# A change to a kernel

A Trainium2 kernel in raw Bass. Each change is traced through the code before it is run; then its result is given, and at the end why.

## The inputs

From the reference program:

~~~python
D_MODEL = 1024
BATCH = 1
SEQ = 128
DEPTH = 1
DEC_BATCH = 1
DEC_SEQ = 128
PAST_LEN = 128
GRID_W = 64
N_HEADS = 8
HEAD_K = D_MODEL // N_HEADS
HEAD_V = D_MODEL // N_HEADS
HGRN_K = N_HEADS * HEAD_K
HGRN_V = N_HEADS * HEAD_V
CHUNK = 16
CONV_DIM = D_MODEL // 2
CONV_WIDTH = 31
N_EXPERTS = 64
N_GROUPS = 8
TOPK_GROUPS = 4
TOP_K = 8
EXPERT_FF = 256
SHARED_FF = 256
ROUTED_SCALE = 2.5
N_MOD = 6
EPS = 1e-6
IN_COLS = 3 * HGRN_K + 2 * HGRN_V + 2 * CONV_DIM + 2 * D_MODEL
kernel_name = 'hybrid_hgrn2_conformer_moe_prefix_diffusion'
_drawn_inputs = setup_inputs
def setup_inputs(seed: int = 0) -> dict:
    key = jax.random.key(seed)
    ks = jax.random.split(key, 32)
    def nrm(k, shape, scale):
        return jax.random.normal(k, shape, jnp.float32) * scale
    d = D_MODEL
    return {
        'x_prompt': nrm(ks[0], (BATCH, SEQ, d), 1.0),
        'x_sample': nrm(ks[1], (DEC_BATCH, DEC_SEQ, d), 1.0),
        'state_hgrn': nrm(ks[2], (DEC_BATCH, DEPTH, 2, N_HEADS, HEAD_K, HEAD_V), 0.3),
        'c': nrm(ks[3], (DEC_BATCH, d), 1.0),
        'c_ctx': nrm(ks[4], (d,), 1.0),
        'w_ada': nrm(ks[5], (DEPTH, d, N_MOD * d), 0.5 * d ** -0.5),
        'b_ada': nrm(ks[6], (DEPTH, N_MOD * d), 0.02),
        'norm1_g': 1.0 + nrm(ks[7], (DEPTH, d), 0.02),
        'w_in': nrm(ks[8], (DEPTH, d, IN_COLS), d ** -0.5),
        'hgrn_lb_logits': nrm(ks[9], (DEPTH, 2, HGRN_K), 0.5),
        'hgrn_norm_g': 1.0 + nrm(ks[10], (DEPTH, HGRN_V), 0.02),
        'w_proj_hgrn': nrm(ks[11], (DEPTH, HGRN_V, d), HGRN_V ** -0.5),
        'conv_dw_w': nrm(ks[12], (DEPTH, CONV_WIDTH, CONV_DIM), CONV_WIDTH ** -0.5),
        'conv_dw_b': nrm(ks[13], (DEPTH, CONV_DIM), 0.02),
        'conv_norm_g': 1.0 + nrm(ks[14], (DEPTH, CONV_DIM), 0.02),
        'conv_norm_b': nrm(ks[15], (DEPTH, CONV_DIM), 0.02),
        'w_proj_conv': nrm(ks[16], (DEPTH, CONV_DIM, d), CONV_DIM ** -0.5),
        'w_out': nrm(ks[17], (DEPTH, d, d), d ** -0.5),
        'norm2_g': 1.0 + nrm(ks[18], (DEPTH, d), 0.02),
        'w_router': nrm(ks[19], (DEPTH, d, N_EXPERTS), d ** -0.5),
        'router_bias': nrm(ks[20], (DEPTH, N_EXPERTS), 0.01),
        'w_expert_gate_up': nrm(ks[21], (DEPTH, N_EXPERTS, d, 2 * EXPERT_FF), d ** -0.5),
        'w_expert_down': nrm(ks[22], (DEPTH, N_EXPERTS, EXPERT_FF, d), EXPERT_FF ** -0.5),
        'w_shared_gate_up': nrm(ks[23], (DEPTH, d, 2 * SHARED_FF), d ** -0.5),
        'w_shared_down': nrm(ks[24], (DEPTH, SHARED_FF, d), SHARED_FF ** -0.5),
        'final_norm_g': 1.0 + nrm(ks[25], (d,), 0.02),
    }
def setup_inputs(seed=0):
    import zlib
    import numpy as np
    out = dict(_drawn_inputs(seed))
    spreads = {}
    factors = {'state_hgrn': 8.0,
     'norm1_g': 2.875,
     'hgrn_norm_g': 6.231,
     'conv_dw_b': 19.177,
     'conv_norm_g': 29.614,
     'conv_norm_b': 37.912,
     'final_norm_g': 7.965,
     'norm2_g': 4.464,
     'router_bias': 3.184}
    for name, (base, spread) in spreads.items():
        noise = np.random.default_rng([zlib.crc32(name.encode()), seed]).standard_normal(out[name].shape)
        drawn = base * np.exp(spread * noise) if base else spread * noise
        out[name] = jnp.asarray(drawn.astype(out[name].dtype))
    for name, factor in factors.items():
        out[name] = (out[name] * factor).astype(out[name].dtype)
    return out
~~~

## The kernel

This version passes the check below. Parts that the changes do not touch are left out, as marked.

~~~python
from contextlib import ExitStack
import concourse.bass as bass
from concourse import mybir
from concourse.alu_op_type import AluOpType as ALU
ACT = mybir.ActivationFunctionType
F32 = mybir.dt.float32
F32R = mybir.dt.float32r
I32 = mybir.dt.int32
U32 = mybir.dt.uint32
AX = mybir.AxisListType.X
P = 128
D = 1024
KD = D // P
NS = 2
T = NS * P
H = 8
NE = 64
FF = 256
TOPK = 8
ROUTED_SCALE = 2.5
EPS = 1e-6
CW = 31
CC = 4
PAD = CW // 2
UW = P + 2 * PAD
C = 64
LEVELS = 7
NX = T * TOPK // C
NI = NE + NX
ITERS = NI // 4
MAIN = NE // 4
BIG = 3.0e38
C_ID, C_MASK = 0, P
C_TRI = C_MASK + LEVELS * P
C_TRIE = C_TRI + P
C_IOTA = C_TRIE + NE
C_LT = C_IOTA + C
C_ECOL = C_LT + 64
C_SUM = C_ECOL + 1
C_ALL = C_SUM + NS
R_C, R_BADA, R_G1, R_G2, R_HG, R_LB = 0, 16, 64, 72, 80, 88
R_DWB, R_CNG, R_CNB = 104, 108, 112
R_ALL = 116
Q0, V0, ZF0, ZB0, OG0, U0, GZ0 = 0, 1024, 2048, 3072, 4096, 5120, 6144
M_SH1, M_SC1, M_GT1, M_SH2, M_SC2, M_GT2 = 0, 8, 16, 24, 32, 40
KB = 1024
BASE = 16512
class Own:
    def __init__(self, eng, sem):
        self.eng, self.sem, self.n = eng, sem, 0
    def mark(self, instruction):
        instruction.then_inc(self.sem, 1)
        self.n += 1
        return self.n
    def wait(self, n=None):
        self.eng.wait_ge(self.sem, self.n if n is None else n)
    def step(self, instruction):
        self.mark(instruction)
        self.wait()
def build(nc, A, outs):
    y_prompt, y_sample, new_state = outs
    ctx = ExitStack()
    with ctx:
        def at(name, kb, shape, dt=F32):
            return nc.alloc_sbuf_tensor_at(name, shape, dt, offset=BASE + int(kb * KB))
        def sem(name):
            return ctx.enter_context(nc.semaphore(name))
# ... lines 68 to 70 left out
        att = at("att", 80, [P, 16, P])
        og = at("og", 88, [P, H, T])
        x_t = at("x_t", 96, [P, KD, T])
        h_t = at("h_t", 104, [P, KD, T])
        qk = at("qk", 112, [P, 4, 16 * P])
        xn = at("xn", 128, [P, NS, D])
        fg = at("fg", 144, [P, 2, 16 * P])
        o_t = at("o_t", 144, [P, H, T])
        k_tok = at("k_tok", 152, [P, 16, P])
        x_tok = at("x_tok", 160, [P, NS, D])
        v_tok = at("v_tok", 160, [P, NS, D])
        s0 = at("s0", 168, [P, 16, P])
        upad = at("upad", 176, [P, CC, NS, UW])
        conv = at("conv", 181, [P, CC, T])
        tmp = at("tmp", 185, [P, 2, 512])
        consts = at("consts", 189, [P, C_ALL])
        vec = at("vec", 194.5, [P, P])
        small = at("small", 195, [P, 256])
        ones = at("ones", 196, [P, P])
        dw = at("dw", 196.5, [P, CW, CC])
        rows = at("rows", 197, [P, P])
        rows_dw = at("rows_dw", 198, [P, P])
        s_new = at("s_new", 197, [P, 16, P])
        k_mix = at("k_mix", 197, [P, 16 * P])
        w_r = at("w_r", 181, [P, KD, NE])
        c_pad = at("c_pad", 205, [P, KD, 32])
        b_router = at("b_router", 207, [P, NE])
        mod = at("mod", 207.25, [P, 48, NS])
        w_gu = [at(f"w_gu{i}", 24 * i, [P, KD, 2 * FF]) for i in range(4)]
        w_dn = [at(f"w_dn{i}", 24 * i + 16, [P, 2, D]) for i in range(4)]
        h_hi = at("h_hi", 112, [P, NS, KD, P], F32R)
        h_lo = at("h_lo", 120, [P, NS, KD, P], F32R)
        x1 = at("x1", 128, [P, NS, D])
        g2row = at("g2row", 136, [P, NS, D])
        xg = [at(f"xg{i}", 144 + 4 * i, [P, KD, P]) for i in range(2)]
        sel_p = [at(f"sel_p{i}", 182 + i, [P, NS, P], F32R) for i in range(2)]
        sel_t = [at(f"sel_t{i}", 154 + i, [P, T], F32R) for i in range(2)]
        act_t = at("act_t", 156, [P, 2, P])
        act_r = at("act_r", 157, [P, 2 * P])
        sil = at("sil", 158, [P, 2 * P])
        y_hi = [at(f"y_hi{i}", 160 + 2 * i, [P, 512], F32R) for i in range(2)]
        y_lo = [at(f"y_lo{i}", 164 + 2 * i, [P, 512], F32R) for i in range(2)]
        fin_g = at("fin_g", 168, [P, D])
        pos_i = at("pos_i", 172, [P, NS, NI + 4])
        comb_i = at("comb_i", 173, [P, NS, NI + 4])
        comb_p = [at(f"comb_p{i}", 174 + i / 32, [P, NS, 2]) for i in range(2)]
        w_slot = [at(f"w_slot{i}", 174.125 + i / 32, [P, 1]) for i in range(2)]
        e_row = at("e_row", 174.5, [P, NX + 4], I32)
        act_s = at("act_s", 176, [P, 2, T])
        sil_s = at("sil_s", 178, [P, 2, T])
        w_sg = at("w_sg", 144, [P, KD, 2 * FF])
        w_sd = at("w_sd", 160, [P, 2, D])
        diag2 = at("diag2", 176, [P, T])
        inv2 = at("inv2", 177, [P, T])
        h_full = at("h_full", 96, [P, NS, KD, P])
        fin = at("fin", 96, [P, NS, D])
        fin_sq = at("fin_sq", 112, [P, NS, D])
        rt = at("rt", 197, [P, 2048])
        def pb(name):
            return ctx.enter_context(nc.psum_tensor(name, [P, 512], F32))
        bank = [pb(f"bank{i}") for i in range(8)]
        y_acc = [[bank[4 + 2 * s + h] for h in range(2)] for s in range(NS)]
        ident = consts[:, C_ID:C_ID + P]
        def sm(lo, n):
            return small[:, lo:lo + n]
        csil = sm(0, 16)
        gain1 = sm(16, 16)
        gain2 = sm(32, 16)
        lb = sm(48, 16)
        oml = sm(64, 16)
        csig = sm(80, 16)
        ssq = sm(96, 2)
        rms = sm(98, 2)
        ssq_c = sm(100, 2)
        rms_c = sm(102, 2)
        ssq_o = sm(104, 16)
        rms_o = sm(120, 16)
        mhalf = sm(136, 16)
        ms2 = sm(152, 2)
        rms2 = sm(154, 2)
        ssqf = sm(156, 2)
        rmsf = sm(158, 2)
        nwork = small[0:1, 162:163].bitcast(I32)
        mod_v = mod[:, :, :]
        s_x, s_cst, s_rows, s_s0, s_wr, s_fing = map(sem, ("x_loaded", "consts_loaded", "rows_loaded", "s0_loaded", "router_loaded", "fing_loaded"))
        s_w = [sem(f"ring_loaded{i}") for i in range(4)]
        s_gu = [sem(f"gu_loaded{i}") for i in range(4)]
        s_dn = [sem(f"dn_loaded{i}") for i in range(4)]
        s_init = sem("init_done")
        own_dve, own_act, own_pool = sem("own_dve"), sem("own_act"), sem("own_pool")
        vec_ready, vec_copied = sem("vec_ready"), sem("vec_copied")
        ssq_ready, rms_ready = sem("ssq_ready"), sem("rms_ready")
        s_pad, part_ready, part_copied = sem("pad_zeroed"), sem("ada_partial"), sem("ada_partial_copied")
        c_sig, c_silu = sem("c_sig"), sem("c_silu")
        xt_ready, xt_copied = sem("xt_ready"), sem("xt_copied")
        xn_done = sem("xn_done")
        mod_ready, mod_done = sem("mod_ready"), sem("mod_done")
        proj_ready = sem("proj_ready")
        act_evac, dve_evac = sem("act_evac"), sem("dve_evac")
        u_gated, fk_done, og_sig = sem("u_gated"), sem("fk_done"), sem("og_sig")
        sc_ready, sc_used = sem("scores_ready"), sem("scores_used")
        mix_done = sem("keys_mixed")
        q_done, k_done, tot_done = sem("q_updated"), sem("k_updated"), sem("totals_done")
# ... lines 174 to 185 left out
        hr_lo = sem("h2_lo_done")
        s_sg, s_sd = sem("shared_gate_up_loaded"), sem("shared_down_loaded")
        cnt_ready, nx_done, end_ready, oh_done = map(sem, ("count_ready", "nx_done", "end_ready", "onehot_done"))
        posm_done, pt1_ready, pt1_copied = sem("posm_done"), sem("post_ready"), sem("post_copied")
# ... lines 190 to 193 left out
        t_ready, t_evac = sem("act_t_ready"), sem("act_t_evac")
        dn_ready, hi_ready, y_ready = sem("dn_ready"), sem("y_hi_ready"), sem("y_split_ready")
        loop_done, y_done, x2_done, sqf_done, f_ssq, f_rms, out_done, s_out = map(sem, ("loop_done", "y_done", "x2_done", "x2_squared", "final_ssq", "final_rms", "out_done", "stored"))
        def cols(w, c0):
            return w.rearrange("(k p) c -> p k c", p=P)[:, :, c0:c0 + 512]
# ... lines 199 to 212 left out
        def tile_of(name):
            src = blocks[number[name]][1]
            k, n = src.shape[1], src.shape[2]
            return ring[number[name] % 4][:, 0:k * n].rearrange("p (k c) -> p k c", k=k)
# ... lines 217 to 219 left out
        for name, n, by in ([(f"xt{j}", 1, "act") for j in range(4)] + [(f"h{j}", 1, "dve") for j in range(4)]
                            + [("u1", 2, "act"), ("u2", 2, "act"), ("q0", 2, "act"), ("zf0", 2, "act"), ("zb0", 2, "act"),
                               ("q1", 2, "act"), ("zf1", 2, "act"), ("zb1", 2, "act"), ("v0", 2, "act"), ("v1", 2, "act"),
                               ("og0", 2, "dve"), ("og1", 2, "dve"), ("ga0", 2, "act"), ("ga1", 2, "act"), ("gb0", 2, "act"),
                               ("gb1", 2, "act"), ("pc", 4, "dve"), ("kt", 4, "act"), ("st", 4, "act"), ("ph0", 2, "dve"), ("ph1", 2, "dve"), ("wo0", 2, "dve"), ("wo1", 2, "dve"),
                               ("t1", 4, "act"), ("g2", 4, "act"), ("hr", 4, "act"), ("sg", 1, "act"), ("su", 1, "dve")]):
            for j in range(n):
                if by == "act":
# ... lines 228 to 233 left out
        def fill_bank(name, j=0):
            return bank[fill_no[name, j] % 4]
        def released(eng, name):
            if name[:3] == "ada":
                eng.wait_ge(part_ready, int(name[3:]) + 1)
            else:
                last = {"pc": ("pc", 3)}.get(name, (name, 1))
                eng.wait_ge(proj_ready, fill_no[last] + 1)
        def evacuated(eng, name, j=0):
            eng.wait_ge(fills[fill_no[name, j]][2], fills[fill_no[name, j]][3])
        def filled(eng, name, j=0):
            eng.wait_ge(proj_ready, fill_no[name, j] + 1)
        def query_mix(level, g):
            m = 1 << level
            base = qk[:, 0, g * P:(g + 1) * P]
            dims = [list(base.ap[0]), [2 * m, P // (2 * m)], [16 * P + m, 2]]
            if m > 1:
                dims.append([1, m])
            return bass.AP(base.tensor, base.offset, dims)
        def halves(arr, level):
            m = 1 << level
            return arr.rearrange("p (n h m) -> p n h m", h=2, m=m)
        off = [0]
        def r(n, *shape):
            v = rt[:, off[0]:off[0] + n]
            off[0] += n
            return v
# ... lines 261 to 270 left out
        best = r(16).rearrange("p (s j) -> p s j", s=NS)
        mask = r(NS * NE).rearrange("p (s e) -> p s e", s=NS)
        comb = r(NS * NE).rearrange("p (s e) -> p s e", s=NS)
        wsum = r(2)
        wrec = r(2)
        posm = r(NS * NE).rearrange("p (s e) -> p s e", s=NS)
        nxt = r(4)
        endx = r(2)
        hot = r(NX)
        hot2 = r(NX)
        hotb = r(NX)
        neg = r(P)
        assert off[0] <= 2048
        ecol = consts[:, C_ECOL:C_ECOL + 1]
        iota_x = consts[0:NE, C_IOTA:C_IOTA + NX]
        def loop(eng, pair):
            eng.wait_ge(items_done, 2)
            n = eng.value_load(nwork, min_val=0, max_val=NI)
            with eng.Fori(0, ITERS) as i:
                with eng.If(n > i * 4):
                    for b in range(2):
                        pair(b, i * 2 + b)
        def by_row(x):
            return x.rearrange("(k p) -> k p", p=P)
        loads_small = [(by_row(A["c_ctx"]), rows[R_C:R_C + 8, :]), (by_row(A["c"][0]), rows[R_C + 8:R_C + 16, :]),
                       (by_row(A["b_ada"][0]), rows[R_BADA:R_BADA + 48, :]), (by_row(A["norm1_g"][0]), rows[R_G1:R_G1 + 8, :]),
                       (by_row(A["norm2_g"][0]), rows[R_G2:R_G2 + 8, :]), (by_row(A["hgrn_norm_g"][0]), rows[R_HG:R_HG + 8, :]),
                       (A["hgrn_lb_logits"][0].rearrange("a (k p) -> (a k) p", p=P), rows[R_LB:R_LB + 16, :]),
                       (by_row(A["conv_dw_b"][0]), rows[R_DWB:R_DWB + 4, :]), (by_row(A["conv_norm_g"][0]), rows[R_CNG:R_CNG + 4, :]),
                       (by_row(A["conv_norm_b"][0]), rows[R_CNB:R_CNB + 4, :]),
                       (A["conv_dw_w"][0].rearrange("w (c p) -> (w c) p", p=P), rows_dw[0:CW * CC, :]),
                       (A["router_bias"].broadcast_to([P, NE]), b_router[:, :])]
        block = ctx.enter_context(nc.Block())
        @block.sync
        def _(sp):
            sp.dma_start(consts[:, :], A["consts"]).then_inc(s_cst, 16)
            for x, dst in loads_small[0::2]:
                sp.dma_start(dst, x).then_inc(s_rows, 16)
            for s, name in enumerate(("x_prompt", "x_sample")):
                sp.dma_start(x_tok[:, s, :], A[name][0]).then_inc(s_x, 16)
            for n, (name, src) in enumerate(blocks):
                if n >= 4:
                    released(sp, blocks[n - 4][0])
                sp.dma_start(tile_of(name), src).then_inc(s_w[n % 4], 16)
                if name == "ph1":
                    released(sp, "pc")
                    sp.dma_start(w_r[:, :, :], A["w_router"][0].rearrange("(k p) e -> p k e", p=P)).then_inc(s_wr, 16)
                if name == "v0":
                    sp.dma_start(s0[:, :, :], A["state_hgrn"][0, 0].rearrange("a h k v -> k (a h) v")).then_inc(s_s0, 16)
                if name == "ph1":
                    evacuated(sp, "st", 3)
                    sp.dma_start(w_sd[:, :, :], A["w_shared_down"][0].rearrange("(k p) c -> p k c", p=P)).then_inc(s_sd, 16)
                    sp.dma_start(new_state[0, 0].rearrange("a h k v -> k (a h) v"), s_new[:, :, :]).then_inc(s_state, 16)
                if name == "wo1":
                    released(sp, "ph1")
                    sp.dma_start(w_sg[:, :, :], cols(A["w_shared_gate_up"][0], 0)).then_inc(s_sg, 16)
                    sp.dma_start(fin_g[:, :], A["final_norm_g"].rearrange("(a d) -> a d", a=1).broadcast_to([P, D])).then_inc(s_fing, 16)
            def load(slot, e):
                sp.dma_start(w_gu[slot][:, :, :], gu_src[e]).then_inc(s_gu[slot], 16)
                sp.dma_start(w_dn[slot][:, :, :], dn_src[e]).then_inc(s_dn[slot], 16)
            last = {i: max(n for n in range(len(blocks)) if n % 4 == i) for i in range(4)}
            for slot, over in ((1, (1, 2)), (3, ()), (0, (0, 1)), (2, (3,))):
                for i in over:
                    released(sp, blocks[last[i]][0])
                if slot == 2:
                    released(sp, "wo1")
                if slot == 3:
                    sp.wait_ge(merged, 4)
                load(slot, slot)
            def slots_free(i, b, down):
                if down:
                    sp.wait_ge(dn_ready, i * 4 + (2 * b - 2))
                else:
                    sp.wait_ge(gu_ready, i * 2 + (b - 1))
            with sp.Fori(1, MAIN) as i:
                for b in range(2):
                    slots_free(i, b, False)
                    for slot in (2 * b, 2 * b + 1):
                        sp.dma_start(w_gu[slot][:, :, :], gu_src[i * 4 + slot]).then_inc(s_gu[slot], 16)
                    slots_free(i, b, True)
                    for slot in (2 * b, 2 * b + 1):
                        sp.dma_start(w_dn[slot][:, :, :], dn_src[i * 4 + slot]).then_inc(s_dn[slot], 16)
            sp.wait_ge(items_done, 2)
            n = sp.value_load(nwork, min_val=0, max_val=NI)
            with sp.Fori(MAIN, ITERS) as i:
                with sp.If(n > i * 4):
                    for b in range(2):
                        experts = [sp.value_load(e_row[0:1, bass.ds(i * 4 + (slot - NE), 1)], min_val=0, max_val=NE - 1) for slot in (2 * b, 2 * b + 1)]
                        slots_free(i, b, False)
                        for slot, e in zip((2 * b, 2 * b + 1), experts):
                            sp.dma_start(w_gu[slot][:, :, :], gu_src[bass.ds(e, 1)].rearrange("a p k f -> (a p) k f")).then_inc(s_gu[slot], 16)
                        slots_free(i, b, True)
                        for slot, e in zip((2 * b, 2 * b + 1), experts):
                            sp.dma_start(w_dn[slot][:, :, :], dn_src[bass.ds(e, 1)].rearrange("a p c d -> (a p) c d")).then_inc(s_dn[slot], 16)
            for s, out in enumerate((y_prompt, y_sample)):
                sp.wait_ge(out_done, s + 1)
                sp.dma_start(out[0], fin[:, s, :]).then_inc(s_out, 16)
            sp.wait_ge(s_state, 16)
            sp.wait_ge(s_out, 32)
        @block.gpsimd
        def _(pool):
            own = Own(pool, own_pool)
            def rsqrt(out, in_, n):
                return nc.gpsimd.tensor_tensor(out, in_, mhalf[:, 0:n], ALU.pow)
            nc.gpsimd.memset(c_pad[:, :, :], 0.0).then_inc(s_pad, 1)
            nc.gpsimd.memset(mhalf, -0.5).then_inc(s_init, 1)
            nc.gpsimd.memset(ones[:, :], 1.0).then_inc(s_init, 1)
            nc.gpsimd.memset(upad[:, :, :, :], 0.0).then_inc(s_init, 1)
            pool.wait_ge(s_init, 3)
            pool.wait_ge(ssq_ready, 1)
            rsqrt(rms, ssq, 2).then_inc(rms_ready, 1)
            pool.wait_ge(vec_copied, 3)
            for half in range(2):
                for d in range(2):
                    for j in range(2):
                        evacuated(pool, f"{('zf', 'zb')[d]}{half}", j)
                        for hh in range(2):
                            hd = half * 4 + j * 2 + hh
                            c = slice(hd * T, (hd + 1) * T)
                            i = d * H + hd
                            nc.gpsimd.tensor_scalar(fg[:, d, c], fg[:, d, c], oml[:, i:i + 1], lb[:, i:i + 1],
# ... lines 392 to 426 left out
        def _(act):
# ... lines 428 to 438 left out
            def copy_partial(j):
                act.wait_ge(part_ready, j + 1)
                if j >= 2:
                    act.wait_ge(mod_ready, j - 1)
                nc.scalar.activation(tmp[:, j % 2, :], bank[4 + j % 2][:, :], ACT.Copy).then_inc(part_copied, 1)
            for j in range(4):
                filled(act, f"xt{j}")
                nc.scalar.activation(x_t[:, 2 * j:2 * j + 2, :].rearrange("p k t -> p (k t)"), fill_bank(f"xt{j}")[:, :],
                                     ACT.Copy).then_inc(act_evac, 1)
# ... lines 448 to 451 left out
            for j in range(2):
                filled(act, "u1", j)
                for c in range(2):
                    ins = nc.scalar.activation(upad[:, 2 * j + c, :, PAD:PAD + P],
# ... lines 456 to 459 left out
            for j in range(2):
                filled(act, "u2", j)
                nc.scalar.activation(tmp[:, j, :], fill_bank("u2", j)[:, :], ACT.Sigmoid).then_inc(act_evac, 1)
            act.wait_ge(u_gated, 2)
            copy_partial(ada_after["u2"])
            def heads(arr, half, j):
                h0 = (half * 4 + j * 2) * T
                return arr[:, h0:h0 + 2 * T]
            for half in range(2):
                for j in range(2):
                    filled(act, f"q{half}", j)
                    nc.scalar.activation(heads(qk[:, 1, :], half, j), fill_bank(f"q{half}", j)[:, :], ACT.Copy).then_inc(act_evac, 1)
                copy_partial(ada_after[f"q{half}"])
                for d, z in enumerate(("zf", "zb")):
                    for j in range(2):
                        filled(act, f"{z}{half}", j)
                        src = fill_bank(f"{z}{half}", j)[:, :]
                        nc.scalar.activation(heads(fg[:, d, :], half, j), src, ACT.Sigmoid)
                        nc.scalar.activation(heads(qk[:, 2 + d, :], half, j), src, ACT.Sigmoid, scale=-1.0).then_inc(act_evac, 1)
                    copy_partial(ada_after[f"{z}{half}"])
            def mix_keys(level):
                if level:
                    act.wait_ge(k_done, 2 * level)
                    act.wait_ge(sc_ready, 4 * (level + 1))
                else:
                    act.wait_ge(fk_done, 32)
                dst = halves(k_mix[:, :], level)
                nc.scalar.activation(dst[:, :, 0, :], halves(qk[:, 2, :], level)[:, :, 0, :], ACT.Copy)
                nc.scalar.activation(dst[:, :, 1, :], halves(qk[:, 3, :], level)[:, :, 1, :], ACT.Copy).then_inc(mix_done, 1)
            for half in range(2):
                for s in range(NS):
                    filled(act, f"v{half}", s)
                    nc.scalar.activation(v_tok[:, s, half * 512:(half + 1) * 512], fill_bank(f"v{half}", s)[:, :], ACT.Copy).then_inc(act_evac, 1)
                    if half == 1 and s == 0:
# ... lines 494 to 497 left out
            for half in range(2):
                for j in range(2):
                    n = half * 2 + j
                    filled(act, f"og{half}", j)
                    if n < 2:
                        act.wait_ge(mod_ready, 12)
# ... lines 504 to 508 left out
            for name, dst in (("ga", ga), ("gb", gb)):
                for half in range(2):
                    for j in range(2):
                        filled(act, f"{name}{half}", j)
                        h0 = half * 4 + j * 2
                        nc.scalar.activation(dst[:, h0:h0 + 2, :].rearrange("p h t -> p (h t)"), fill_bank(f"{name}{half}", j)[:, :],
# ... lines 515 to 522 left out
            def o_and_squares(g):
                act.wait_ge(o_ready, g + 1)
                src = bank[4 + g % 2][:, :]
                nc.scalar.activation(o_t[:, 2 * g:2 * g + 2, :].rearrange("p h t -> p (h t)"), src, ACT.Copy)
                if g >= 2:
                    act.wait_ge(ob_ready, g - 1)
                nc.scalar.activation(tmp[:, g % 2, :], src, ACT.Square).then_inc(o_copied, 1)
            def four_heads(name, dst, j):
                filled(act, name, j)
                nc.scalar.activation(dst[:, 4 * j:4 * j + 4, :].rearrange("p a b -> p (a b)"), fill_bank(name, j)[:, :], ACT.Copy).then_inc(act_evac, 1)
            act.wait_ge(tot_done, LEVELS)
# ... lines 534 to 551 left out
            for name, dst in (("t1", x1), ("g2", g2row)):
# ... lines 553 to 555 left out
                for s in range(NS):
                    for hf in range(2):
                        filled(act, name, 2 * s + hf)
                        nc.scalar.activation(dst[:, s, hf * 512:(hf + 1) * 512], fill_bank(name, 2 * s + hf)[:, :], ACT.Copy).then_inc(act_evac, 1)
            act.wait_ge(lg_ready, 1)
            act.wait_ge(s_state, 16)
            nc.scalar.activation(rt[:, 0:NS * NE], bank[4][:, 0:NS * NE], ACT.Sigmoid).then_inc(lg_sig, 1)
            for j in range(4):
                filled(act, "hr", j)
                s, hf = j // 2, j % 2
                src = fill_bank("hr", j)[:, :].rearrange("t (p k) -> t p k", k=KD)
                ps = slice(64 * hf, 64 * hf + 64)
                nc.scalar.activation(h_hi[:, s, :, ps].rearrange("t k p -> t p k"), src, ACT.Copy)
                nc.scalar.activation(h_full[:, s, :, ps].rearrange("t k p -> t p k"), src, ACT.Copy).then_inc(act_evac, 1)
            filled(act, "sg", 0)
            nc.scalar.activation(sil_s[:, :, :].rearrange("p c t -> p (c t)"), fill_bank("sg")[:, :], ACT.Silu).then_inc(act_evac, 1)
            act.wait_ge(ga_ready, 1)
            nc.scalar.activation(xg[0][:, 0:4, :].rearrange("p k n -> p (k n)"), bank[0][:, :], ACT.Copy).then_inc(ga_evac, 1)
            def pair(b, p):
                act.wait_ge(ga_ready, p + 2)
                nc.scalar.activation(xg[1 - b][:, 0:4, :].rearrange("p k n -> p (k n)"), bank[0][:, :], ACT.Copy).then_inc(ga_evac, 1)
                act.wait_ge(gu_ready, p + 1)
                nc.scalar.activation(sil[:, :], bank[2 + b][:, 0:FF], ACT.Silu).then_inc(sil_ready, 1)
                act.wait_ge(t_ready, p + 1)
                nc.scalar.activation(act_t[:, :, :].rearrange("p c n -> p (c n)"), bank[2 + b][:, 0:2 * P], ACT.Copy).then_inc(t_evac, 1)
                for h in range(2):
                    act.wait_ge(dn_ready, p * 2 + (h + 1))
                    nc.scalar.activation(y_hi[h][:, :], bank[(3 - b, 2 + b)[h]][:, :], ACT.Copy).then_inc(hi_ready, 1)
            loop(act, pair)
            for s in range(NS):
                act.wait_ge(x2_done, s + 1)
                nc.scalar.activation(fin_sq[:, s, :], fin[:, s, :], ACT.Square, accum_out=ssqf[:, s:s + 1]).then_inc(sqf_done, 1)
        @block.vector
        def _(dve):
            own = Own(dve, own_dve)
            V = nc.vector
# ... lines 592 to 608 left out
            def modulation(j0, j1, ready):
                dve.wait_ge(mod_ready, ready)
                for s in range(NS):
                    last = V.tensor_tensor(mod_v[:, j0:j1, s], bank[7][:, 256 + 2 * j0:256 + 2 * j1].rearrange("p (j s) -> p j s", s=NS)[:, :, s],
                                           vec[:, R_BADA + j0:R_BADA + j1], ALU.add)
                    last.then_inc(mod_done, 1)
                dve.wait_ge(mod_done, 2 if j0 == 0 else 4)
            def gains(dst, scale, gain):
                g = dst.rearrange("p (k s) -> p k s", s=NS)
                for s in range(NS):
                    own.step(V.scalar_tensor_tensor(g[:, :, s], mod_v[:, scale:scale + 8, s], 1.0, vec[:, gain:gain + 8], ALU.add, ALU.mult))
            modulation(0, 16, 4)
            gains(gain1, M_SC1, R_G1)
            for j in range(4):
                filled(dve, f"h{j}")
                for kk in range(2):
                    for s in range(NS):
# ... lines 626 to 655 left out
            def score_tiles(level):
                for g in range(4):
                    n = 4 * (level + 1) + g
                    dve.wait_ge(sc_ready, n + 1)
                    src = bank[4 + n % 2][:, :].rearrange("p (a t) -> p a t", a=4)
                    dst = att[:, 4 * g:4 * g + 4, :]
                    if level < 0:
                        V.tensor_tensor(dst, src, ident.unsqueeze(1).broadcast_to([P, 4, P]), ALU.mult).then_inc(sc_used, 1)
                    else:
                        V.copy_predicated(dst, mask_of[level].bitcast(U32), src).then_inc(sc_used, 1)
# ... lines 666 to 673 left out
            def og_gate(half):
                for j in range(2):
                    n = half * 2 + j
                    dve.wait_ge(og_sig, n + 1)
                    for hh in range(2):
                        hd = half * 4 + j * 2 + hh
                        ins = V.scalar_tensor_tensor(og[:, hd, :], fill_bank(f"og{half}", j)[:, hh * T:(hh + 1) * T], vec[:, R_HG + hd:R_HG + hd + 1],
                                                     tmp[:, n % 2, hh * T:(hh + 1) * T], ALU.mult, ALU.mult)
                    ins.then_inc(dve_evac, 1)
# ... lines 683 to 722 left out
            def branch(key, arr, j):
                filled(dve, *key)
                dd = arr[:, 2 * j:2 * j + 2, :].rearrange("p h t -> p (h t)")
                V.tensor_tensor(dd, dd, fill_bank(*key)[:, :], ALU.mult).then_inc(dve_evac, 1)
# ... lines 727 to 729 left out
            def normed(g):
                dve.wait_ge(ob_ready, g + 1)
                oo = o_t[:, 2 * g:2 * g + 2, :].rearrange("p h t -> p (h t)")
                own.step(V.tensor_tensor(oo, oo, bank[6][:, :], ALU.mult))
                V.tensor_tensor(oo, oo, og[:, 2 * g:2 * g + 2, :].rearrange("p h t -> p (h t)"), ALU.mult).then_inc(ob_used, 1)
# ... lines 735 to 750 left out
            for j in range(4):
                key = (f"wo{j // 2}", j % 2)
                filled(dve, *key)
                for kk in range(2):
                    for s in range(NS):
# ... lines 756 to 779 left out
            def one_hots(b, p2):
                for s in range(NS):
                    V.tensor_tensor(sel_p[b][:, s, :].rearrange("t (e j) -> t e j", e=2), iota2,
                                    pos_i[:, s, bass.ds(p2, 2)].unsqueeze(2).broadcast_to([P, 2, C]), ALU.is_equal)
                ins = V.tensor_copy(comb_p[b][:, :, :], comb_i[:, :, bass.ds(p2, 2)])
                ins.then_inc(built, 1)
# ... lines 786 to 843 left out
            one_hots(0, 0)
            filled(dve, "su")
            evacuated(dve, "sg")
            V.tensor_tensor(act_s[:, :, :].rearrange("p c t -> p (c t)"), sil_s[:, :, :].rearrange("p c t -> p (c t)"), fill_bank("su")[:, :], ALU.mult).then_inc(dve_evac, 1)
            dve.wait_ge(pt1_ready, 1)
            V.tensor_copy(tmp[0:NE, 0, :], bank[6][0:NE, :]).then_inc(pt1_copied, 1)
# ... lines 850 to 855 left out
            def transposed(b, p1):
                dve.wait_ge(pt_ready, p1)
                V.tensor_copy(sel_t[b][:, :], bank[0][:, 0:T])
                V.tensor_copy(w_slot[b][0:C, :], bank[0][0:C, T:T + 1])
                V.tensor_copy(w_slot[b][C:P, :], bank[0][C:P, T + 1:T + 2]).then_inc(pt_evac, 1)
            def right_half(b, p1):
                dve.wait_ge(gbk_ready, p1)
                V.tensor_copy(xg[b][:, 4:8, :].rearrange("p k n -> p (k n)"), bank[1][:, :]).then_inc(gbk_evac, 1)
            one_hots(1, 2)
            right_half(0, 1)
            transposed(0, 1)
            def pair(b, p):
                right_half(1 - b, p + 2)
                dve.wait_ge(sil_ready, p + 1)
                dve.wait_ge(pt_evac, p + 1)
                V.scalar_tensor_tensor(act_r[:, :], bank[2 + b][:, FF:2 * FF], w_slot[b][:, 0:1], sil[:, :], ALU.mult, ALU.mult).then_inc(act_ready, 1)
                transposed(1 - b, p + 2)
                one_hots(b, p * 2 + 4)
                for h in range(2):
                    dve.wait_ge(hi_ready, p * 2 + (h + 1))
                    V.tensor_tensor(y_lo[h][:, :], bank[(3 - b, 2 + b)[h]][:, :], y_hi[h][:, :].bitcast(F32), ALU.subtract).then_inc(y_ready, 1)
            loop(dve, pair)
            V.memset(small[:, 179:180], 0.0).then_inc(loop_done, 1)
            dve.wait_ge(s_fing, 16)
# ... lines 880 to 892 left out
        def _(pe):
            mm = nc.tensor.matmul
            def arrived(name):
                n = number[name]
                pe.wait_ge(s_w[n % 4], 16 * (n // 4 + 1))
            def open_fill(name, j=0):
                n = fill_no[name, j]
                if n >= 4:
                    pe.wait_ge(fills[n - 4][2], fills[n - 4][3])
                return bank[n % 4]
# ... lines 903 to 907 left out
            def to_channels(name, src, j):
                b = open_fill(*name)
                for kk in range(2):
                    for s in range(NS):
                        k = 2 * j + kk
                        ins = nc.tensor.transpose(b[:, kk * T + s * P:kk * T + (s + 1) * P], src[:, s, k * P:(k + 1) * P], ident)
                return ins
            for j in range(4):
                to_channels((f"xt{j}", 0), x_tok, j).then_inc(proj_ready, 1)
            def ada_partial(j):
                arrived(f"ada{j}")
                if j >= 2:
                    pe.wait_ge(part_copied, j - 1)
                w = tile_of(f"ada{j}")
                for k in range(KD):
                    g = k % 4
                    ins = mm(bank[4 + j % 2][32 * g:32 * g + 32, :], c_pad[:, k, :], w[:, k, :], start=(k < 4), stop=(k >= 4))
                ins.then_inc(part_ready, 1)
            def ada_sum(j):
                pe.wait_ge(part_copied, j + 1)
                for c in range(4):
                    col = 256 + 2 * (4 * j + c)
                    ins = mm(bank[7][:, col:col + 2], tmp[:, j % 2, c * P:(c + 1) * P], consts[:, C_SUM:C_SUM + NS], start=True, stop=True)
                ins.then_inc(mod_ready, 1)
            def ada(j0, j1):
                for j in range(j0, j1 + 1):
                    if j < j1:
                        ada_partial(j)
                    if j > j0:
                        ada_sum(j - 1)
# ... lines 938 to 1029 left out
            def heads_out(g):
                if g >= 2:
                    pe.wait_ge(o_copied, g - 1)
                for i in range(4):
                    at_ = 4 * g + i
                    h, s = at_ // 2, at_ % 2
                    out = bank[4 + g % 2][:, i * P:(i + 1) * P]
                    ins = mm(out, v_tok[:, s, h * P:(h + 1) * P], att[:, at_, :], start=True, stop=(s == 0))
                    if s:
                        mm(out, s0[:, h, :], qk[:, 1, at_ * P:(at_ + 1) * P], start=False, stop=False)
                        ins = mm(out, s0[:, H + h, :], qk[:, 0, at_ * P:(at_ + 1) * P], start=False, stop=True)
                ins.then_inc(o_ready, 1)
            def squares(g):
                pe.wait_ge(o_copied, g + 1)
                if g == 0:
                    pe.wait_ge(mod_done, 4)
                else:
                    pe.wait_ge(oms_done, g)
                for i in range(4):
                    col = 384 + 4 * g + i
                    ins = mm(bank[7][:, col:col + 1], tmp[:, g % 2, i * P:(i + 1) * P], ones[:, 0:1], start=True, stop=True)
                ins.then_inc(osq_ready, 1)
            def spread(g):
                pe.wait_ge(odiag_done, g + 1)
                if g:
                    pe.wait_ge(ob_used, g)
                mm(bank[6][:, :], ones[:, :], tmp[:, g % 2, :], start=True, stop=True).then_inc(ob_ready, 1)
            def keys_by_token(j):
                b = open_fill("kt", j)
                for i in range(4):
                    d, h = divmod(4 * j + i, H)
                    ins = nc.tensor.transpose(b[:, i * P:(i + 1) * P], qk[:, 2 + d, 2 * h * P:(2 * h + 1) * P], ident)
                ins.then_inc(proj_ready, 1)
            def final_states(j):
                b = open_fill("st", j)
                evacuated(pe, "kt", j)
                for i in range(4):
                    h = (4 * j + i) % H
                    ins = mm(b[:, i * P:(i + 1) * P], k_tok[:, 4 * j + i, :], v_tok[:, 0, h * P:(h + 1) * P], start=True, stop=True)
                ins.then_inc(proj_ready, 1)
# ... lines 1070 to 1094 left out
            def sum_squares(j):
                pe.wait_ge(x1_sq, j + 1)
                if j == 0:
                    pe.wait_ge(o_copied, 4)
                for s in range(NS):
                    for c in range(2):
                        ins = mm(bank[4 + s][:, 0:1], tmp[:, j % 2, c * T + s * P:c * T + (s + 1) * P], ones[:, 0:1], start=(j == 0 and c == 0), stop=(j == 3 and c == 1))
                ins.then_inc(ssq2_ready, 1)
            def to_tokens(name, src, j):
                s, hf = j // 2, j % 2
                b = open_fill(name, j)
                for i in range(4):
                    ins = nc.tensor.transpose(b[:, i * P:(i + 1) * P], src[:, 4 * hf + i, s * P:(s + 1) * P], ident)
                ins.then_inc(proj_ready, 1)
# ... lines 1109 to 1134 left out
            def shared_up(name, c):
                b = open_fill(name) if c == 0 else fill_bank(name)
                col = (0 if name == "sg" else FF) + c * P
                for k in range(KD):
                    ins = mm(b[:, c * T:(c + 1) * T], w_sg[:, k, col:col + P], h_t[:, k, :], start=(k == 0), stop=(k == KD - 1))
                if c:
                    ins.then_inc(proj_ready, 1)
# ... lines 1142 to 1144 left out
            def gather(b, half, p1):
                for i in range(4):
                    k = 4 * half + i
                    for n, (s, part) in enumerate(((0, h_hi), (0, h_lo), (1, h_hi), (1, h_lo))):
                        ins = mm(bank[half][:, i * P:(i + 1) * P], part[:, s, k, :], sel_p[b][:, s, :], start=(n == 0), stop=(n == 3))
                ins.then_inc(gbk_ready if half else ga_ready, 1)
            def turn(b):
                for s in range(NS):
                    nc.tensor.transpose(bank[0][:, s * P:(s + 1) * P], sel_p[b][:, s, :].bitcast(F32), ident)
                for s in range(NS):
                    ins = mm(bank[0][:, T:T + 2], sel_p[b][:, s, :].bitcast(F32), comb_p[b][:, s, :], start=(s == 0), stop=(s == 1))
                ins.then_inc(pt_ready, 1)
            def scatter(b, s, h, last=False):
                for part in (y_hi, y_lo):
                    ins = mm(y_acc[s][h][:, :], sel_t[b][:, s * P:(s + 1) * P], part[h][:, :], start=False, stop=(last and part is y_lo))
                return ins
# ... lines 1161 to 1167 left out
            ins.then_inc(cnt_ready, 1)
            shared_up("su", 0)
            pe.wait_ge(nx_done, 1)
            mm(bank[5][0:NE, 130:131], consts[0:NE, C_TRIE:C_TRIE + NE], nxt[0:NE, 3:4], start=True, stop=True).then_inc(end_ready, 1)
# ... lines 1172 to 1174 left out
            ins.then_inc(pt1_ready, 1)
            shared_up("su", 1)
            pe.wait_ge(built, 1)
            pe.wait_ge(hr_lo, 4)
# ... lines 1179 to 1181 left out
            pe.wait_ge(pt1_copied, 1)
            for s in range(NS):
                out = bank[5][:, 320 + s * NX:320 + (s + 1) * NX]
                mm(out, tmp[0:NE, 0, s * P:(s + 1) * P], hot[0:NE, :], start=True, stop=False)
                mm(out, neg[0:NE, :], hotb[0:NE, :], start=False, stop=True)
                mm(bank[5][:, 384 + s * NX:384 + (s + 1) * NX], tmp[0:NE, 0, T + s * P:T + (s + 1) * P], hot[0:NE, :], start=True, stop=True)
            mm(bank[5][0:1, 256:256 + NX], consts[0:NE, C_ECOL:C_ECOL + 1], hot[0:NE, :], start=True, stop=True)
            mm(bank[5][0:1, 296:297], nxt[0:NE, 3:4], ones[0:NE, 0:1], start=True, stop=True).then_inc(items_ready, 1)
            evacuated(pe, "su")
            gather(0, 1, 1)
            pe.wait_ge(ga_evac, 1)
            turn(0)
            def shared_down():
                pe.wait_ge(items_done, 2)
                pe.wait_ge(s_sd, 16)
                for s in range(NS):
                    for hf in range(2):
                        for c in range(2):
                            mm(y_acc[s][hf][:, :], act_s[:, c, s * P:(s + 1) * P], w_sd[:, c, hf * 512:(hf + 1) * 512], start=(c == 0), stop=False)
            def gather_next(b, p):
                pe.wait_ge(built, p + 2)
                pe.wait_ge(pt_evac, p + 1)
                gather(1 - b, 0, p + 2)
                pe.wait_ge(gbk_evac, p + 1)
                gather(1 - b, 1, p + 2)
            def gate_up(b, p, i):
                pe.wait_ge(ga_evac, p + 1)
                pe.wait_ge(gbk_evac, p + 1)
                for e in range(2):
                    pe.wait_ge(s_gu[2 * b + e], i * 16 + 16)
                for k in range(KD):
                    for e in range(2):
                        ins = mm(bank[2 + b][e * C:(e + 1) * C, :], xg[b][:, k, e * C:(e + 1) * C], w_gu[2 * b + e][:, k, :], start=(k == 0), stop=(k == KD - 1))
                ins.then_inc(gu_ready, 1)
            def down(b, p, i):
                pe.wait_ge(ga_evac, p + 2)
                turn(1 - b)
                pe.wait_ge(act_ready, p + 1)
                for c in range(2):
                    ins = nc.tensor.transpose(bank[2 + b][:, c * P:(c + 1) * P], act_r[:, c * P:(c + 1) * P], ident)
                ins.then_inc(t_ready, 1)
                for e in range(2):
                    pe.wait_ge(s_dn[2 * b + e], i * 16 + 16)
                pe.wait_ge(t_evac, p + 1)
                for out in (bank[3 - b], bank[2 + b]):
                    h = 0 if out is bank[3 - b] else 1
                    for c in range(2):
                        for e in range(2):
                            ins = mm(out[e * C:(e + 1) * C, :], act_t[:, c, e * C:(e + 1) * C], w_dn[2 * b + e][:, c, h * 512:(h + 1) * 512],
                                     start=(c == 0), stop=(c == 1))
                    ins.then_inc(dn_ready, 1)
            def pair(b, p, i):
                gather_next(b, p)
                pe.wait_ge(y_ready, p * 2 - 1)
                gate_up(b, p, i)
                for h in range(2):
                    if h:
                        pe.wait_ge(y_ready, p * 2)
                    for s in range(NS):
                        scatter(1 - b, s, h)
                down(b, p, i)
            evacuated(pe, "hr", 3)
            gate_up(0, 0, 0)
            shared_down()
            gather_next(0, 0)
            down(0, 0, 0)
            pair(1, 1, 0)
            n = pe.value_load(nwork, min_val=0, max_val=NI)
            with pe.Fori(1, ITERS) as i:
                with pe.If(n > i * 4):
                    for b in range(2):
                        pair(b, i * 2 + b, i)
            pe.wait_ge(loop_done, 1)
            for s in range(NS):
                for h in range(2):
                    ins = scatter(1, s, h, last=True)
                ins.then_inc(y_done, 1)
INPUTS = ["x_prompt", "x_sample", "state_hgrn", "c", "c_ctx", "w_ada", "b_ada", "norm1_g", "w_in", "hgrn_lb_logits", "hgrn_norm_g",
          "w_proj_hgrn", "conv_dw_w", "conv_dw_b", "conv_norm_g", "conv_norm_b", "w_proj_conv", "w_out", "norm2_g", "w_router",
          "router_bias", "w_expert_gate_up", "w_expert_down", "w_shared_gate_up", "w_shared_down", "final_norm_g"]
def constants():
    import numpy as np
    n = np.arange(P)
    out = np.zeros((P, C_ALL), np.float32)
    out[:, C_ID:C_ID + P] = n[:, None] == n
    for level in range(LEVELS):
        out[:, C_MASK + P * level:C_MASK + P * (level + 1)] = ((n[:, None] ^ n) >> level) == 1
    out[:, C_TRI:C_TRI + P] = n[:, None] < n
    out[:NE, C_TRIE:C_TRIE + NE] = n[:NE, None] <= n[:NE]
    out[:, C_IOTA:C_IOTA + C] = n[:C]
    out[:, C_LT:C_LT + 64] = (np.arange(8)[:, None] > np.arange(8)).reshape(-1)
    out[:, C_ECOL] = n
    out[:, C_SUM:C_SUM + NS] = (n % 32)[:, None] == np.arange(NS)
    return out
def kernel(**inputs):
    import numpy as np
    import concourse.bacc as bacc
    from concourse.bass_utils import run_bass_kernel_spmd
    nc = bacc.Bacc("TRN2", target_bir_lowering=False, num_devices=1)
    arrays, aps = {}, {}
    for name in INPUTS:
        array = np.ascontiguousarray(inputs[name])
        arrays[f"in_{name}"] = array
        aps[name] = nc.dram_tensor(f"in_{name}", array.shape, mybir.dt.from_np(array.dtype), kind="ExternalInput").ap()
    arrays["in_consts"] = constants()
    aps["consts"] = nc.dram_tensor("in_consts", (P, C_ALL), F32, kind="ExternalInput").ap()
    shapes = [(1, P, D), (1, P, D), (1, 1, 2, H, P, P)]
    outs = [nc.dram_tensor(f"out_{i}", shape, F32, kind="ExternalOutput").ap() for i, shape in enumerate(shapes)]
    build(nc, aps, outs)
    result = run_bass_kernel_spmd(nc, [arrays], core_ids=[0]).results[0]
    return tuple(result[f"out_{i}"] for i in range(len(shapes)))
~~~

## The check

Each version is built for the chip and then run in the instruction-level simulator with its race detector on. The run must end, and the outputs must be finite and agree with the reference within bounds. A version can fail by a data race, a semaphore race, a deadlock, NaN or inf, wrong values, a read of memory that it has not written, or a refusal by the build. The simulator fills memory that was never written with NaN and refuses most reads of bytes that still belong to an earlier tile. The race detector takes semaphore waits and drains, with what follows from them, as order. Queue order serves between TensorE's matmuls and transposes, except in the row-tile case below; on another engine it does not order a compute instruction's write after an earlier compute instruction's read, whatever the distance. It also counts as data races, when nothing orders them, two engines on one PSUM bank and 32-partition quadrant, reads included; two matmuls from different row tiles of one tiling mode into one bank and quadrant; and two Pool instructions in which different Q7 cores both read or both write the same 16 partitions, the cores being counted from each operand's start partition. A wait on an engine's compute instruction covers its earlier compute instructions. Most reads of SBUF or PSUM bytes last written under another tensor's name are refused, padding included.

## Change 1, to the kernel above

~~~diff
--- before.py
+++ after.py
@@ -1230,22 +1230,28 @@
                             ins = mm(out[e * C:(e + 1) * C, :], act_t[:, c, e * C:(e + 1) * C], w_dn[2 * b + e][:, c, h * 512:(h + 1) * 512],
                                      start=(c == 0), stop=(c == 1))
                     ins.then_inc(dn_ready, 1)
-            def pair(b, p, i):
-                gather_next(b, p)
-                pe.wait_ge(y_ready, p * 2 - 1)
-                gate_up(b, p, i)
+            def last_results(b, p):
                 for h in range(2):
                     if h:
                         pe.wait_ge(y_ready, p * 2)
                     for s in range(NS):
                         scatter(1 - b, s, h)
+            def pair(b, p, i):
+                gather_next(b, p)
+                pe.wait_ge(y_ready, p * 2 - 1)
+                gate_up(b, p, i)
+                last_results(b, p)
                 down(b, p, i)
             evacuated(pe, "hr", 3)
             gate_up(0, 0, 0)
-            shared_down()
             gather_next(0, 0)
             down(0, 0, 0)
-            pair(1, 1, 0)
+            pe.wait_ge(y_ready, 1)
+            gate_up(1, 1, 0)
+            shared_down()
+            gather_next(1, 1)
+            last_results(1, 1)
+            down(1, 1, 0)
             n = pe.value_load(nwork, min_val=0, max_val=NI)
             with pe.Fori(1, ITERS) as i:
                 with pe.If(n > i * 4):
~~~

### Trace

1. The diff, in order.
 - Hunk a: the scatter loop of `pair` moves into `last_results(b, p)`. It touches y_acc (banks 4 to 7), sel_t, y_hi, y_lo and y_ready.
 - Hunk b: `pair` calls `last_results`; its order is unchanged.
 - Hunk c: `shared_down()` leaves its place after `gate_up(0, 0, 0)`. `pair(1, 1, 0)` is spelled out as wait y_ready 1, `gate_up(1, 1, 0)`, `shared_down()`, `gather_next(1, 1)`, `last_results(1, 1)`, `down(1, 1, 0)`. Touched: banks 0 to 7, xg, w_sd, act_s, s_sd, items_done, gu_ready, ga_ready, gbk_ready.

2. `last_results`: for b=1, p=1 it waits y_ready 2 at h=1, as the old loop did. In a middle trip (i=5, b=0, p=10) gather_next, y_ready 19, gate_up, scatter with y_ready 20 and down come in the old order. In the last trip (i=31, b=1, p=63) the waits are 125 and 126. Nothing changes in `pair`.

3. Can `gate_up(1, 1, 0)` run before `gather_next(1, 1)`? It reads xg[1], filled from `gather_next(0, 0)`. It waits ga_evac 2 and gbk_evac 2. ACT's pair(0,0) supplies ga_evac 2 after ga_ready 2, and Vector's pair(0,0) supplies gbk_evac 2. It writes bank 3, which down(0,0,0) filled for h=0. ACT reads bank 3 into y_hi[0], then Vector waits hi_ready 1, reads it and raises y_ready to 1. The retained `pe.wait_ge(y_ready, 1)` closes that bank.

4. Is there a cycle? ACT's pair(1,1) waits ga_ready 3 before gu_ready 2; PE reaches gather_next(1,1) without needing anything from ACT's pair 1. It needs built 3 and pt_evac 2, both from Vector's pair(0,0). SP's first reload waits gu_ready 1 and dn_ready 2, and the next gu_ready 2. Each is reached. items_done 2 must already come for ACT's loop to start. No cycle in the printed lines.

5. Are the accumulators opened before use? shared_down has `start=(c == 0)` on y_acc, and the first scatter is in last_results(1,1), after it. Between the old and new place, down(0) uses banks 0, 2 and 3, and gather_next(0,0) banks 0 and 1. Banks 4 to 7 are untouched, so the flags hold.

6. What do the operands of shared_down share bytes with? act_s is at 176 to 178 KiB; the loop's comb_p (174), sel_p (182 to 184), sel_t (154 to 156), act_t, act_r and sil (156 to 159) avoid it. w_sd is `at("w_sd", 160, [P, 2, D])`: 2·1024·4 = 8192 bytes, 160 to 168. y_hi[0] is 160 to 162, y_hi[1] 162 to 164, y_lo[0] 164 to 166, y_lo[1] 166 to 168. All four lie exactly on w_sd.

7. Who ordered those writes against w_sd before? The old PE order was shared_down (with `pe.wait_ge(s_sd, 16)`), then down(0,0,0), whose dn_ready 1 released ACT's y_hi[0]. Now down(0,0,0) comes first. At dn_ready 1 ACT writes `y_hi[h]` with h=0, and no printed wait on s_sd precedes that; the only printed one stands inside shared_down.

8. Does another chain cover the DMA? ACT does wait s_state 16, for the store SP issues just after the w_sd load. The Trainium skill's DMA page states that completion is not FIFO per issuing engine. PE's waits on s_gu likewise name other DMAs. Unless the s_state wait covers it, the load of w_sd and ACT's write of y_hi[0] are two unordered writes to 160 to 162 KiB. Omitted ACT and PE lines could hold an s_sd wait; none is printed.

9. What follows at shared_down? PE has waited y_ready 1, so y_hi[0] and y_lo[0] are certainly written. Its first matmul, s=0, hf=0, c=0, reads w_sd[:, 0, 0:512], bytes 160 to 162, last written as y_hi[0]. That read would be refused. The hf=1 matmuls read 162 to 164 and 166 to 168, which ACT and Vector write for h=1 with no y_ready 2 wait before them: another race.

10. Weighing: the shared weights are overwritten before use on every schedule, so a pass is almost excluded. First met is ACT's y_hi[0] write, unordered with the w_sd load once the s_sd wait sits behind it, unless the s_state wait covers the load. The refused read in shared_down comes later and is the close alternative, should the load count as ordered. Forecast: a data race on the bytes of w_sd.

Verdict before the run: it fails with a data race (chance of passing: 2 in 100).

### Result

The version read memory that it had not written, or went out of bounds.

~~~text
RuntimeError: Attempt to read data for sbuf tensor w_sd_119 (id: 76) accessed memory that's potentially conflicting with
  - y_hi0_104 (line 65, 
~~~

## Trying a fix

Step 9 found this fault: the refused read of `w_sd_119` is in `shared_down`, and `y_hi0_104` is `y_hi[0]`. The message is cut after "line 65,", so further tensors are unseen. The products must precede `dn_ready` 1, so `shared_down()` goes between `gather_next(0, 0)` and `down(0, 0, 0)`.

~~~diff
--- before.py
+++ after.py
@@ -1246,8 +1246,8 @@
             gate_up(0, 0, 0)
             gather_next(0, 0)
+            shared_down()
             down(0, 0, 0)
             pe.wait_ge(y_ready, 1)
             gate_up(1, 1, 0)
-            shared_down()
             gather_next(1, 1)
             last_results(1, 1)
~~~

Every read of `w_sd` and the wait for `s_sd` now precede `dn_ready` 1 and 2, which release all `y_hi` and `y_lo` writes. `gather_next(0, 0)` only needs banks 0 and 1, `built` 2 and evacuations that do not depend on the shared products. The early `gate_up(1, 1, 0)` stays: `y_ready` 1 frees bank 3, and both halves of `xg[1]` are awaited. An unseen dependence is the remaining risk, and it is small. Chance of passing: 93 in 100.

The patched version passed the check.

The run confirms the order in which `shared_down()` reads `w_sd` before the expert results land there; the patched version was not run on a chip. The patch cures the fault. It gives up `gate_up(1, 1, 0)` ahead of the shared products. The forecast's "all `y_hi` and `y_lo` writes" is false: `dn_ready` 1 and 2 release only the first pair's. Placing `w_sd` on bytes that nothing else writes before its last read, if there are such, would be another mend.

## Why change 1 failed

The deciding rule is the checker's: most reads of bytes last written under another tensor's name are refused. Before the change, `shared_down()` stood ahead of `down(0, 0, 0)` on PE, so every read of `w_sd` came before the first release of ACT's write.

A chip would be harmed too (not run): by the code's own offsets, expert results replace part of the shared weights, giving wrong values.

The trace in hindsight. Steps 6, 7 and 9 reached the cause, and step 9 foretold the refused read. Step 10 ranked it wrongly: "First met is ACT's y_hi[0] write, unordered with the w_sd load". Step 8 found no printed wait on `s_sd` that orders the load before ACT's write, but ACT's wait for `s_state` 16, on the store that SP issues just after the load, covers it; how long before the load is issued does not matter, as the detector goes by waits. The overwrite needs no omitted line: `pe.wait_ge(y_ready, 1)` stands before `shared_down()`, so `y_hi[0]` has been written before the read on every schedule, and the read is refused. The refused read deserved first place. The message does not say whether the detector would also object to the load.

Step 2 has a false number: "i=31, b=1, p=63" with waits 125 and 126. NX = 256·8/64 = 32, NI = 96 and ITERS = 24, so the last trip is i=23, p=47, with waits 93 and 94. The conclusion stands.

The second fault, the `hf=1` reads against `y_hi[1]` and `y_lo[1]`, is closed in the patched version by order: all reads of `w_sd` stand on PE before `down(0, 0, 0)` raises `dn_ready`.

To carry over. When a read is moved behind an instruction whose semaphore releases writers, check whether those writers' buffers share the read's byte range. If a wait already puts the other tensor's write before the read, and the read's own data was loaded before that write, rank the refused read above a race that is only possible.
